# A change to a kernel

A Trainium2 kernel in raw Bass. Each change is traced through the code before it is run; then its result is given, and at the end why.

## The inputs

From the reference program:

~~~python
D_MODEL = 1024
BATCH = 1
SEQ = 256
DEPTH = 2
MLA_HEADS = 8
MLA_NOPE = 64
MLA_ROPE = 32
MLA_QK = MLA_NOPE + MLA_ROPE
MLA_V = 64
Q_LORA = 384
KV_LORA = 256
ROPE_THETA = 10000.0
Q_BLOCK = 128
MLA_WIDTH = MLA_HEADS * MLA_V
HG_HEADS = 4
HG_DK = 128
HG_DV = 128
HG_CHUNK = 32
HG_KW = HG_HEADS * HG_DK
HG_WIDTH = HG_HEADS * HG_DV
D_FF = -(-8 * D_MODEL // (3 * 256)) * 256
NORM_EPS = 1e-6
IN_SPLITS = (Q_LORA, KV_LORA, MLA_ROPE, HG_KW, HG_KW, HG_WIDTH, HG_WIDTH, D_MODEL, D_MODEL)
D_IN = sum(IN_SPLITS)
HEAD_DIM = 64
N_ATTN_HEADS = 8
N_KV_HEADS = 2
GQA_GROUP = N_ATTN_HEADS // N_KV_HEADS
ATTN_WIDTH = N_ATTN_HEADS * HEAD_DIM
KV_WIDTH = N_KV_HEADS * HEAD_DIM
ROPE_DIM = HEAD_DIM // 4
ROPE_THETA_2 = 500000.0
DILATED_PATTERNS = ((128, 1), (512, 4), (2048, 16))
ATTN_BLOCK = 128
SSM_HEAD_DIM = 64
SSM_HEADS = 16
SSM_INNER = SSM_HEADS * SSM_HEAD_DIM
SSM_GROUPS = 2
D_STATE = 128
CONV_WIDTH = 4
CHUNK = 128
CONV_CH = SSM_INNER + 2 * SSM_GROUPS * D_STATE
def setup_inputs(seed=0):
    out = dict(first_inputs(seed))
    for name, value in second_inputs(seed + 1).items():
        if name != "x":
            out[name + "_2"] = value
    return out
def setup_inputs(seed=0):
    import zlib
    import numpy as np
    out = dict(_drawn_inputs(seed))
    spreads = {}
    factors = {'mla_norm_cq': 8.0,
     'mla_norm_ckv': 8.0,
     'mla_q_norm': 8.0,
     'mla_k_norm': 8.0,
     'hg_out_norm': 3.833,
     'conv_b_2': 5.426,
     'ssm_norm_2': 14.013,
     'norm_ffn_2': 3.865,
     'final_norm_2': 8.146}
    for name, (base, spread) in spreads.items():
        noise = np.random.default_rng([zlib.crc32(name.encode()), seed]).standard_normal(out[name].shape)
        drawn = base * np.exp(spread * noise) if base else spread * noise
        out[name] = __import__('jax').numpy.asarray(drawn.astype(out[name].dtype))
    for name, factor in factors.items():
        out[name] = (out[name] * factor).astype(out[name].dtype)
    return out
~~~

## The kernel

This version passes the check below. Parts that the changes do not touch are left out, as marked.

~~~python
import math
from contextlib import ExitStack
import numpy as np
import concourse.bass as bass
from concourse import mybir
F32 = mybir.dt.float32
F32R = mybir.dt.float32r
I32 = mybir.dt.int32
U8 = mybir.dt.uint8
ALU = mybir.AluOpType
ACT = mybir.ActivationFunctionType
AX = mybir.AxisListType
P = 128
T = 256
NT = T // P
D = 1024
KD = D // P
# ... lines 18 to 21 left out
RING = 6
SLOT = 1024
QL, KVL, RA = 384, 256, 32
HA, NOPE, DQK, DV = 8, 64, 96, 64
# ... lines 26 to 30 left out
SH, SP, SI, SN = 16, 64, 1024, 128
# ... lines 32 to 41 left out
class Progress:
# ... lines 43 to 45 left out
        self.k, self.layer = 0, None
    def begin(self, layer):
        self.layer = layer
    def mark(self, name=None):
        self.k += 1
        if name is not None:
            self.table[self.layer, name] = self.k
        return self.sem, 1
# ... lines 54 to 57 left out
    def of(self, what, g):
        return self.sem, (self.old[what, g] if self.old else 1)
    def at(self, layer, name):
        return self.sem, (self.old[layer, name] if self.old else 1)
    def now(self, layer):
        return self.sem, self.k
# ... lines 64 to 144 left out
        self.slot_no, self.turn, self.before, self.pair, self.pair_turn = {}, {}, {}, {}, {}
# ... lines 146 to 219 left out
BASE, SLOTS = {}, []
for _layer in LAYERS:
    BASE[_layer] = len(SLOTS)
# ... lines 223 to 229 left out
def build(nc, A, out, table):
    ctx = ExitStack()
    with ctx:
        def sb(name, shape, dt=F32):
            return ctx.enter_context(nc.sbuf_tensor(name, shape, dt))
        def sem(name):
            return ctx.enter_context(nc.semaphore(name))
        x = sb("x", [P, NT, D])
        h_both = sb("h_both", [P, KD, 2, T], F32R)
        h_hi, h_lo = h_both[:, :, 0, :], h_both[:, :, 1, :]
# ... lines 240 to 242 left out
        w_hi = sb("w_hi", [P, RING, SLOT], F32R)
        w_lo = sb("w_lo", [P, RING, SLOT], F32R)
        gains = sb("gains", [P, D])
        gcol = sb("gcol", [P, 2, KD])
        gqk = sb("gqk", [P, 2])
        const = sb("const", [P, C_END])
        masks = sb("masks", [P, 6, 32], U8)
        lbs = sb("lbs", [P, 2, HG])
        lbw = sb("lbw", [P, 16])
        lbc = sb("lbc", [P, 2, HG])
        small = sb("small", [P, 208])
        halves = sb("halves", [P, 2])
        epsilons = sb("epsilons", [P, 32])
        ssm = sb("ssm", [P, 352])
        rows = sb("rows", [P, P])
        conv = sb("conv", [P, 60])
        arena = sb("arena", [P, 26112])
        csT = sb("csT", [P, T], F32R)
        head_row = sb("head_row", [P, SH], F32R)
        acc = [ctx.enter_context(nc.psum_tensor(f"acc{i}", [P, 512], F32)) for i in range(4)]
        misc_all = ctx.enter_context(nc.psum_tensor("misc", [P, 4, 512], F32))
        misc = [misc_all[:, i, :] for i in range(4)]
        ident = const[:, C_ID:C_ID + P]
        tri = const[:, C_TRI:C_TRI + P]
        stat = {"h": (h_hi, h_lo), "st": (st_hi, st_lo)}
        def carve(at, *shape):
            v = arena[:, at:at + int(np.prod(shape))]
            names = "abcd"[:len(shape)]
            if len(shape) == 1:
                return v
            return v.rearrange(f"p ({' '.join(names)}) -> p {' '.join(names)}",
                               **{c: s for c, s in zip(names[1:], shape[1:])})
        hrow = carve(0, NT, D)
        xdump = carve(2048, NT, D)
# ... lines 277 to 285 stand in the diff
        X = carve(4096, 2, 1024)
        zq = carve(6144, NT, 512)
        zf = carve(7168, NT, 512)
        vh = carve(8192, NT, 512)
        sg = carve(9216, NT, 512)
        QK = carve(10240, NT, 16, DQK)
        hQ, hK, hP, hR = (carve(18432 + 1024 * i, 1024) for i in range(4))
        AT = carve(22528, HG, 3, P)
        near = carve(10240, HG, NT, 32)
        odd = carve(7168, 1024)
        twice = carve(3584, 2, 11264)[:, :, 3584:4608]
        sq = carve(14336, 2, 16, DQK)
        hdump = carve(14336, NT, HG, DK)
        zqkv = carve(4096, NT, 512 + KVD)
        xd = carve(5664, NT, XBC)
        xs = carve(5664, NT, SI)
        zs = carve(8736, NT, SI)
        xc = carve(13344, 12, T + TAPS - 1)
        cv = carve(16452, 12, T)
        cbm = carve(19524, 2, 384)
        Ex = (carve(20292, 2, 384), carve(21060, 2, 384), carve(22852, 2, 384))
        ys = carve(2048, NT, SI)
        qkT = (carve(14336, 16, T), carve(10784, HB // 2 + 1, T))
        va = (carve(13312, NT, HA, DV), zqkv[:, :, 640:768].rearrange("p t (h d) -> p t h d", h=HKV))
        Sx = ([carve(at, 512) for at in (24064, 24576, 6144, 6656)], [carve(21828 + 512 * i, 512) for i in range(4)])
        PTx = (carve(25088, 2, 512), carve(23876, 2, 512))
        oh = carve(7168, NT, 512)
        rope = (carve(24064, 4, 16, 16), carve(24900, 4, NT * 10, 8))
        prm = ssm[:, 0:48]
        dt_u, dt_m, dt_v, dt_a = (ssm[:, 48 + 32 * i:80 + 32 * i] for i in range(4))
        ea = ssm[:, 176:192]
        cs = ssm[:, 192:240]
        ncx = ssm[:, 240:256]
# ... lines 319 to 325 left out
        PE, AC, DV_, PO = (Progress(nc, ctx, n, table) for n in
                           ("tensor_steps", "scalar_steps", "vector_steps", "gpsimd_steps"))
# ... lines 328 to 355 left out
        def bc(ap, shape):
            return ap.to_broadcast(shape)
# ... lines 358 to 365 left out
        def _(sp):
            def x_half(half):
                cols = slice(half * 512, half * 512 + 512)
                sp.dma_start(x[:, :, cols], A["x"][:, cols].rearrange("(t p) d -> p t d", p=P)).then_inc(x_in[half], 16)
# ... lines 370 to 396 left out
            def freed(g):
                if g == RING:
                    others()
                if g >= RING:
                    sp.wait_ge(*DV_.of("lo", g - RING))
            def ffn_load(layer, s, kind, i, q):
                block, l = layer
                suffix = "_2" if block else ""
                g = BASE[layer] + s
# ... lines 406 to 417 left out
            def layer_loads(layer):
                block, l = layer
                o = ORD[block]
                for s, (name, i) in enumerate(o.slot_of):
                    c = o.chunks[name]
                    k0, nk = c.slots[i]
                    g = BASE[layer] + s
# ... lines 425 to 454 left out
        def _(pe):
# ... lines 456 to 459 left out
            def low(dst, st, k, t, rhs, last):
# ... lines 461 to 467 left out
            def run_slot(layer, name, i):
# ... lines 469 to 472 left out
                g = BASE[layer] + s
# ... lines 474 to 487 left out
                for kk in range(nk):
# ... lines 489 to 493 left out
                    for t in range(NT):
                        at = kk * c.ncols
                        cells.append((acc[2 * o.pair[name] + t][:, 0:c.ncols], st, tile, t, i == 0 and kk == 0,
                                      i == len(c.slots) - 1 and kk == nk - 1,
                                      w_hi[:, g % RING, at:at + c.ncols], w_lo[:, g % RING, at:at + c.ncols]))
                def sweep(cells, normed):
                    pe.wait_ge(*AC.of("hi", g))
# ... lines 501 to 506 left out
                    pe.wait_ge(*DV_.of("lo", g))
# ... lines 508 to 513 left out
                    for dst, st, tile, t, first, last, hi, lo in cells:
                        mm = low(dst, st, tile, t, hi, last)
                    return mm
                if (name, i) in LAST_SLOTS:
                    sweep(cells[0::2], ())
                    mm = sweep(cells[1::2], ())
                else:
                    mm = sweep(cells, ())
                mm.then_inc(*PE.slot("used", g))
# ... lines 523 to 540 left out
            def scores(layer, g):
# ... lines 542 to 544 left out
                for i, hd in enumerate(heads):
                    mm = pe.matmul(b[:, i * keys:(i + 1) * keys], qk[0:DQK, hd, nq * P:(nq + 1) * P],
                                   qk[0:DQK, HB + hd, 0:keys], start=True, stop=True)
                mm.then_inc(*PE.mark(f"S{g}"))
            def paired_scores(layer, g):
# ... lines 550 to 552 left out
                for i in range(n):
                    pair = first_head(1, g) + i
                    for half in range(2):
                        rows_ = slice(DB * half, DB * half + DB)
                        mm = pe.matmul(banks[half][:, i * keys:(i + 1) * keys], qkT[1][rows_, pair, nq * P:(nq + 1) * P],
                                       qkT[1][rows_, HB // 2, 0:keys], start=True, stop=True)
                        last.append(mm)
                last[-2].then_inc(*PE.mark(f"S{g}"))
                last[-1].then_inc(*PE.mark(f"S{g + 1}"))
            def weigh(layer, g):
# ... lines 563 to 569 left out
                for j, n in enumerate(groups):
                    for m in range(pairs):
                        cols = slice((j * pairs + m) * P, (j * pairs + m + 1) * P)
                        for k in range(nk):
                            for u in range(2):
                                i = 2 * m + u
                                at = (i * nk + k) * P
                                mm = pe.matmul(b[64 * u:64 * u + 64, cols],
                                               va[block][:, k, (first_head(block, n) + i) // per_kv, :],
                                               PTx[block][:, n % 2, at:at + P], start=(k == 0), stop=(k == nk - 1))
                mm.then_inc(*PE.mark(f"O{g}"))
# ... lines 581 to 618 left out
            def shared_a(layer, name, kind, i):
# ... lines 620 to 634 left out
                elif kind == "G":
# ... lines 636 to 640 left out
                    for n in range(HG * NT // 2 if i < 2 else HG * NT):
                        tile = n * P
                        for r in range(4 if i < 6 else 2):
                            own = slice(tile + 32 * r, tile + 32 * r + 32)
                            out_ = b[32 * r:32 * r + 32, n * 32:n * 32 + 32]
                            if i < 2:
                                own = slice(own.start + i * 512, own.stop + i * 512)
                                mm = pe.matmul(b[32 * r:32 * r + 32, n * 64:n * 64 + 64], hK[:, own],
                                               twice[:, :, own], start=True, stop=True)
                            elif i < 6:
                                mm = pe.matmul(out_, keys[:, own], queries[:, own], start=True, stop=True)
                            elif i == 6:
                                left, right = (slice(tile + 64 * r + 32 * u, tile + 64 * r + 32 * u + 32) for u in range(2))
                                mm = pe.matmul(b[64 * r:64 * r + 32, n * 32:n * 32 + 32], keys[:, left],
                                               queries[:, right], start=True, stop=True)
                            else:
                                mm = pe.matmul(b[32 * r:32 * r + 32, n * 64:n * 64 + 64], keys[:, own],
                                               queries[:, tile + 64:tile + P], start=True, stop=True)
                    mm.then_inc(*PE.mark(name))
                elif name == "GX":
                    pe.wait_ge(*DV_.at(layer, "X8"))
                    b = bank_of(layer, name)
                    for hd in range(HG):
                        mm = pe.matmul(b[:, hd * P:(hd + 1) * P], X[:, 0, hd * T:hd * T + P],
                                       X[:, 0, hd * T + P:hd * T + T], start=True, stop=True)
                    mm.then_inc(*PE.mark(name))
                elif kind == "oH":
# ... lines 668 to 671 left out
                    for hd in range(HG):
                        cols = slice(hd * P, (hd + 1) * P)
                        if i == 0:
                            mm = pe.matmul(b[:, cols], AT[:, hd, 0, :], vh[:, 0, cols], start=True, stop=True)
                        else:
                            pe.matmul(b[:, cols], AT[:, hd, 2, :], vh[:, 0, cols], start=True, stop=False)
                            mm = pe.matmul(b[:, cols], AT[:, hd, 1, :], vh[:, 1, cols], start=False, stop=True)
                    mm.then_inc(*PE.mark(name))
# ... lines 680 to 690 left out
            def shared_b(layer, name, kind, i):
# ... lines 692 to 713 left out
                elif name == "cs":
# ... lines 715 to 718 left out
                    pe.matmul(b[:, 32:48], bc(tri[:, P - 1:P], [P, P]), dt_a[:, 0:16], start=True, stop=True)
                    for t in range(NT):
                        for r0 in (0, 32):
                            mm = pe.matmul(b[r0:r0 + 32, 64 + t * P:64 + (t + 1) * P], ssm[:, 144 + 16 * t:176 + 16 * t],
                                           tri, start=True, stop=True)
                    mm.then_inc(*PE.mark(name))
                elif kind == "cr":
# ... lines 726 to 730 left out
                    for k in range(2):
                        for u in range(2):
                            hd = 2 * (i + k) + u
                            mm = pe.matmul(banks[k][:, u * T:(u + 1) * T], bc(head_row[:, hd:hd + 1], [P, P]),
                                           csT[:, :], start=True, stop=True)
                        mm.then_inc(*PE.mark(f"cr{i + k}"))
                elif kind == "y":
# ... lines 738 to 741 left out
                    for u in range(2):
                        hd = 2 * i + u
                        E = Ex[PAIRS.index(i) % 3][:, u, :]
                        cols = slice(hd * SP, (hd + 1) * SP)
                        pe.matmul(b[:, u * SP:(u + 1) * SP], E[:, 0:P], xs[:, 0, cols], start=True, stop=True)
                        at = P + u * SP
                        pe.matmul(b[:, at:at + SP], E[:, P:2 * P], xs[:, 0, cols], start=True, stop=False)
                        mm = pe.matmul(b[:, at:at + SP], E[:, 2 * P:3 * P], xs[:, 1, cols], start=False, stop=True)
                    mm.then_inc(*PE.mark(name))
# ... lines 751 to 754 left out
                else:
                    raise ValueError(name)
            def feed_forward(layer):
                o = ORD[layer[0]]
                base = BASE[layer] + o.ffn0
                def gate_up(g):
                    pe.wait_ge(*DV_.at(layer, "wo0.t1"))
                    banks = acc[2 * o.pair["wo0"]:2 * o.pair["wo0"] + 2]
                    for q in range(4):
                        if q == 1:
                            shared(layer, "mT2")
                            shared(layer, "mT3")
                        cells = [(banks[t][:, :], 2 * q + kk, t, q == 0 and kk == 0, q == 3 and kk == 1,
                                  slice(kk * 512, kk * 512 + 512)) for kk in range(2) for t in range(NT)]
                        r = (g + q) % RING
                        pe.wait_ge(*AC.of("hi", g + q))
                        pe.wait_ge(*AC.at(layer, f"hi.mT{q}"))
                        for dst, tile, t, first, last, cols in cells:
                            high(dst, stat["h"], tile, t, w_hi[:, r, cols], first)
                        pe.wait_ge(*DV_.of("lo", g + q))
                        for dst, tile, t, first, last, cols in cells:
                            cross(dst, stat["h"], tile, t, w_lo[:, r, cols])
                        pe.wait_ge(*DV_.at(layer, f"mT{q}"))
                        for dst, tile, t, first, last, cols in cells:
                            mm = low(dst, stat["h"], tile, t, w_hi[:, r, cols], last)
                        mm.then_inc(*PE.slot("used", g + q))
                def gate_up_turned(g, behind, between=None):
                    pe.wait_ge(*DV_.at(layer, behind))
                    for q in range(4):
                        if between is not None and q == 2:
                            between()
                        cells = [(misc[n], 2 * q + kk, slice(kk * 512 + n * P, kk * 512 + n * P + P))
                                 for kk in range(2) for n in range(4)]
# ... lines 788 to 798 stand in the diff
                    spare = acc[2 * o.pair["wo1"]:2 * o.pair["wo1"] + 2]
                    pe.wait_ge(*DV_.at(layer, "wo1.t1"))
                    pe.wait_ge(*PO.at(layer, "r.mT"))
                    for t in range(NT):
                        c = RS + M_Y + t
                        tr = pe.transpose(spare[1][:, t * P:(t + 1) * P], bc(small[:, c:c + 1], [P, P]), ident)
                    tr.then_inc(*PE.mark("r_row"))
                    pe.wait_ge(*DV_.at(layer, "f0"))
                    for kk in range(2):
                        for t in range(NT):
                            at = kk * T + t * P
                            tr = pe.transpose(spare[0][:, at:at + P], f_act[:, t, kk * P:(kk + 1) * P], ident)
                    tr.then_inc(*PE.mark("fT0"))
                def down_cells(g, i, halves, tiles=range(NT)):
                    q = (g - base) % 2
                    return [(acc[2 * half + t][:, :], q + 2 * (i % 2), t, i == 0 and q == 0,
                             i == 10 and q == 1, slice(half * 512, half * 512 + 512))
                            for half in halves for t in tiles]
                def down_sweep(g, i, cells, first_use=False):
                    r = g % RING
                    pe.wait_ge(*AC.of("hi", g))
                    if first_use:
                        pe.wait_ge(*AC.at(layer, f"fT{i}"))
                    for dst, tile, t, first, last, cols in cells:
                        high(dst, stat["st"], tile, t, w_hi[:, r, cols], first)
                    pe.wait_ge(*DV_.of("lo", g))
                    for dst, tile, t, first, last, cols in cells:
                        cross(dst, stat["st"], tile, t, w_lo[:, r, cols])
                    if first_use:
                        pe.wait_ge(*DV_.at(layer, f"fT{i}"))
                    for dst, tile, t, first, last, cols in cells:
                        mm = low(dst, stat["st"], tile, t, w_hi[:, r, cols], last)
                    return mm
                def down(g, i):
                    for q in range(2):
                        down_sweep(g + q, i, down_cells(g + q, i, range(2)), q == 0).then_inc(*PE.slot("used", g + q))
                def last_rows(g):
                    for t in range(NT):
                        down_sweep(g, 10, down_cells(g, 10, (0,), (t,)), t == 0)
                        down_sweep(g + 1, 10, down_cells(g + 1, 10, (0,), (t,))).then_inc(*PE.mark(f"x_half{t}"))
                        mm = down_sweep(g, 10, down_cells(g, 10, (1,), (t,)))
                        if t:
                            mm.then_inc(*PE.slot("used", g))
                        mm = down_sweep(g + 1, 10, down_cells(g + 1, 10, (1,), (t,)))
                        mm.then_inc(*(PE.slot("used", g + 1) if t else PE.mark("x_row0")))
                def last_down(g):
                    down_sweep(g, 10, down_cells(g, 10, (0,)), True)
                    down_sweep(g + 1, 10, down_cells(g + 1, 10, (0,))).then_inc(*PE.mark("x_half"))
                    down_sweep(g, 10, down_cells(g, 10, (1,))).then_inc(*PE.slot("used", g))
                    down_sweep(g + 1, 10, down_cells(g + 1, 10, (1,), (0,))).then_inc(*PE.mark("x_tile"))
                    if layer != LAYERS[-1]:
                        after = LAYERS[LAYERS.index(layer) + 1]
                        PE.begin(after)
                        shared(after, "nT0")
                        shared(after, "nT1")
                        PE.begin(layer)
                    down_sweep(g + 1, 10, down_cells(g + 1, 10, (1,), (1,))).then_inc(*PE.slot("used", g + 1))
                g = base
                gate_up(g)
                gate_up_turned(g + 4, "mT3", between=turn_first)
                pe.wait_ge(*DV_.at(layer, "r_row"))
                pe.wait_ge(*DV_.at(layer, "fT0"))
# ... lines 861 to 867 stand in the diff
                if layer == LAYERS[-1]:
                    last_rows(g + 6)
                else:
                    last_down(g + 6)
            for layer in LAYERS:
                PE.begin(layer)
                for item in ORD[layer[0]].plan:
                    if item[0] == "slot":
                        run_slot(layer, item[1], item[2])
                    elif item[1].startswith("pad"):
                        continue
                    elif item[1] not in ("mT2", "mT3") and (item[1] not in ("nT0", "nT1") or layer == LAYERS[0]):
                        shared(layer, item[1])
                feed_forward(layer)
        @block_.scalar
        def _(act):
            split = [0]
            def split_until(layer, n):
                n = min(BASE[layer] + n, TOTAL)
                for g in range(split[0], n):
                    act.wait_ge(*landed_at(g))
                    if g >= RING:
                        act.wait_ge(*PE.of("used", g - RING))
                    w = words(g)
                    act.activation(w_hi[:, g % RING, 0:w], w_raw[:, g % RING, 0:w], ACT.Copy)\
                        .then_inc(*AC.slot("hi", g))
                split[0] = max(split[0], n)
            def wait_bank(layer, name):
                split_until(layer, ORD[layer[0]].before["misc", name] + LOOK)
                act.wait_ge(*PE.at(layer, name))
                return misc[ORD[layer[0]].turn[name] % 4]
            def wait_product(layer, name):
# ... lines 900 to 902 left out
                act.wait_ge(*PE.of("used", BASE[layer] + end - 1))
                pair = o.pair[name]
                return acc[2 * pair], acc[2 * pair + 1]
            def operand(layer, name):
                where, tile, n, scale = OPERANDS[layer[0]][name]
                b = wait_bank(layer, name)
                act.activation(stat[where][0][:, tile:tile + n, :], b[:, 0:n * T].rearrange("p (k t) -> p k t", k=n),
                               ACT.Copy, scale=scale).then_inc(*AC.mark(f"hi.{name}"))
            def norm_operand(layer, name):
# ... lines 912 to 922 left out
                for k in range(2):
                    act.activation(h_hi[:, 2 * i + k, :], b[:, k * T:(k + 1) * T], ACT.Copy,
# ... lines 925 to 937 left out
                split_until(layer, ORD[block].before["misc", f"S{g}"] + LOOK)
                act.wait_ge(*DV_.at(layer, f"S{g}"))
                n, keys = (4, P) if g < 2 else (2, T)
                for i in range(n):
                    v = Sx[block][g % 4][:, i * keys:(i + 1) * keys]
                    c = (g % 4) * 4 + i
                    r = RS + M_QK + 16 * t + h0 + i
                    scale = small[:, r:r + 1] if block == 0 else float(DB) ** -0.5
                    e = act.activation(v, v, ACT.Exp, scale=scale, bias=small[:, 144 + c:145 + c],
                                       accum_out=small[:, 160 + c:161 + c])
                    e.then_inc(*AC.mark(f"p{g}"))
            def turned_weights(layer, g):
                b = wait_bank(layer, f"PT{g}")
                if g >= 2:
                    act.wait_ge(*PE.at(layer, f"O{g - 2 if layer[0] == 0 else (g - 2) // 2 * 2}"))
                act.activation(PTx[layer[0]][:, g % 2, :], b[:, :], ACT.Copy).then_inc(*AC.mark(f"PT{g}"))
            def weighed(layer, g):
                tile, step, n, t = weighed_cells(layer[0], g)
                b = wait_bank(layer, f"O{g}")
                act.activation(st_hi[:, tile:tile + step * (n - 1) + 1:step, t * P:(t + 1) * P],
                               b[:, 0:n * P].rearrange("p (k q) -> p k q", k=n), ACT.Copy).then_inc(*AC.mark(f"hi.O{g}"))
            def feed_forward(layer):
                o = ORD[layer[0]]
                def silu_first(s):
                    split_until(layer, s + 3 + LOOK)
                    act.wait_ge(*PE.of("used", BASE[layer] + s + 3))
                    act.wait_ge(*PO.at(layer, "r.mT"))
                    for t in range(NT):
                        act.activation(f_silu[:, t, :], acc[2 * o.pair["wo0"] + t][:, 0:FW], ACT.Silu,
                                       scale=inv(layer, "y", t)).then_inc(*AC.mark(f"f0.t{t}"))
                    split_until(layer, s + 4 + LOOK)
                    act.wait_ge(*PE.at(layer, "fT0"))
                    act.activation(st_hi[:, 0:2, :].rearrange("p k t -> p (k t)"), acc[2 * o.pair["wo1"]][:, :],
# ... lines 971 to 980 stand in the diff
                    act.activation(f_silu, f_gate, ACT.Silu).then_inc(*AC.mark(f"f{i}"))
                    act.wait_ge(*DV_.at(layer, f"f{i}"))
                    at = 2 * (i % 2)
                    act.activation(st_hi[:, at:at + 2, :], f_act, ACT.Copy).then_inc(*AC.mark(f"fT{i}"))
                s = o.ffn0
                silu_first(s)
                silu_turned(s + 4, 1)
                s += 10
                for i in range(2, FSTEPS):
                    silu_turned(s, i)
                    s += 6
                split[0] = max(split[0], BASE[layer] + o.slots)
            def copy_product(layer, name, dst, func=ACT.Copy, rms=None):
                banks = wait_product(layer, name)
                n = ORD[layer[0]].chunks[name].ncols
                for t in range(NT):
                    scale = 1.0 if rms is None else inv(layer, rms, t)
                    act.activation(dst(t), banks[t][:, 0:n], func, scale=scale).then_inc(*AC.mark(f"{name}.t{t}"))
            def body_a(layer):
                act.wait_ge(*norms_at(layer))
                for i in range(4):
                    norm_operand(layer, f"nT{i}")
                if layer == LAYERS[0]:
                    split_until(layer, 4)
                    act.wait_ge(x_in[0], 16)
                    act.wait_ge(x_in[1], 16)
                squares(layer, "nT")
                split_until(layer, LOOK + 1)
                if layer == LAYERS[0]:
                    act.wait_ge(shifted, 1)
                    act.activation(lbw[:, 0:8], lbw[:, 0:8], ACT.Exp).then_inc(lb_exp, 1)
                act.wait_ge(*par_at(layer))
                act.wait_ge(*PO.at(layer, "r.nT"))
                for i in range(2):
                    copy_product(layer, f"mla{i}", lambda t: zm[:, t, 336 * i:336 * i + 336], rms="x")
                act.wait_ge(*AC.now(layer))
                for t in range(NT):
# ... lines 1018 to 1022 left out
                    act.wait_ge(*AC.now(layer))
# ... lines 1024 to 1030 left out
                for i in range(2):
                    banks = wait_product(layer, f"ukv{i}")
                    for t in range(NT):
                        kv = banks[t][:, :].rearrange("p (h e) -> p h e", h=4)
                        act.activation(QK[:, t, 8 + 4 * i:12 + 4 * i, 0:NOPE], kv[:, :, 0:NOPE], ACT.Copy)\
                            .then_inc(*AC.mark())
                        act.activation(va[0][:, t, 4 * i:4 * i + 4, :], kv[:, :, NOPE:NOPE + DV], ACT.Copy)\
                            .then_inc(*AC.mark(f"ukv{i}.t{t}"))
                for t in range(NT):
                    src = zm[:, t, QL + KVL:].rearrange("p (a d) -> p a d", a=1)
                    act.activation(QK[:, t, 8:16, NOPE:DQK], bc(src, [P, 8, RA]), ACT.Copy).then_inc(*AC.mark("kpe"))
                act.wait_ge(*AC.now(layer))
# ... lines 1043 to 1046 left out
                for i in range(2):
                    b = wait_bank(layer, f"hqT{i}")
                    act.activation(hQ[:, 512 * i:512 * i + 512], b[:, :], ACT.Copy).then_inc(*AC.mark(f"hqT{i}"))
# ... lines 1050 to 1056 left out
                for t in range(NT):
                    act.activation(zq[:, t, :], banks[t][:, :], ACT.Copy, scale=inv(layer, "x", t))\
# ... lines 1059 to 1061 left out
                for i in range(8):
                    b = wait_bank(layer, f"qkT{i}")
                    act.activation(qkT[0][0:DQK, 2 * i:2 * i + 2, :].rearrange("p h t -> p (h t)"), b[0:DQK, :],
                                   ACT.Copy, scale=gqk[0:DQK, i // 4:i // 4 + 1]).then_inc(*AC.mark(f"qkT{i}"))
                copy_product(layer, "gate0", lambda t: gate[:, t, 0:512], ACT.Tanh, "x/2")
                for i in range(8):
# ... lines 1068 to 1076 left out
                    if i == 6:
                        act.wait_ge(*DV_.at(layer, "G5"))
                        for r in range(4):
                            own = slice(32 * r, 32 * r + 32)
                            act.activation(AT[own, :, 0:2, own], near[own, :, :, :], ACT.Copy).then_inc(*AC.mark())
# ... lines 1082 to 1086 left out
                act.activation(AT[:, :, 2, :], b[:, :].rearrange("p (h q) -> p h q", h=HG), ACT.Copy)\
# ... lines 1088 to 1102 left out
            def body_b(layer):
# ... lines 1104 to 1112 left out
                for t in range(NT):
                    act.activation(paired[:, t, :, :, :], banks[t][:, :].rearrange("p (g h d) -> p h g d", g=2, h=HB // 2),
                                   ACT.Copy, scale=inv(layer, "x", t)).then_inc(*AC.mark(f"q.t{t}"))
                copy_product(layer, "kd", lambda t: zqkv[:, t, 512:512 + KVD], rms="x")
                for i in range(5):
                    b = wait_bank(layer, f"qkT{i}")
                    act.activation(qkT[1][:, i, :], b[:, 0:T], ACT.Copy).then_inc(*AC.mark(f"qkT{i}"))
                def mixed(i):
                    copy_product(layer, f"xb{i}", lambda t: xd[:, t, 512 * i:512 * i + 512], rms="x")
                def channels(i):
                    b = wait_bank(layer, f"xT{i}")
                    act.activation(xc[:, 2 * i:2 * i + 2, TAPS - 1:], b[:, :].rearrange("p (k t) -> p k t", k=2),
                                   ACT.Copy).then_inc(*AC.mark())
# ... lines 1126 to 1135 left out
                def turned_states(i):
# ... lines 1137 to 1139 left out
                    act.activation(xs[:, t, 512 * half:512 * half + 512], b[:, :], ACT.Copy)\
# ... lines 1141 to 1148 left out
                def decays(hp):
# ... lines 1150 to 1154 left out
                    E = Ex[j % 3]
# ... lines 1156 to 1190 left out
                act.wait_ge(*AC.now(layer))
# ... lines 1192 to 1201 left out
                act.wait_ge(*PE.of("used", BASE[layer] + ORD[1].chunk_end("z0") - 1))
# ... lines 1203 to 1233 left out
            act.activation(early[:, :], halves[:, 0:1], ACT.Copy).then_inc(loaded_table, 1)
# ... lines 1235 to 1248 left out
            def final_row(t):
                act.wait_ge(fin_r, t + 1)
                act.wait_ge(fin_gain, t + 1)
                act.activation(hrow[:, t, 0:512], hrow[:, t, 0:512], ACT.Copy, scale=small[:, RS + t:RS + t + 1])\
# ... lines 1253 to 1260 left out
        def _(dve):
            split = [0]
            def split_until(layer, n):
                n = min(BASE[layer] + n, TOTAL)
                for g in range(split[0], n):
                    dve.wait_ge(*AC.of("hi", g))
                    w = words(g)
                    dve.tensor_tensor(w_lo[:, g % RING, 0:w], w_raw[:, g % RING, 0:w],
                                      w_hi[:, g % RING, 0:w].bitcast(F32), ALU.subtract)\
# ... lines 1270 to 1275 left out
            def wait_product(layer, name):
# ... lines 1277 to 1279 left out
                dve.wait_ge(*PE.of("used", BASE[layer] + end - 1))
# ... lines 1281 to 1291 left out
            def norm_operand(layer, name):
# ... lines 1293 to 1299 left out
                for k in range(2):
                    dve.scalar_tensor_tensor(out=h_lo[:, 2 * i + k, :], in0=b[:, k * T:(k + 1) * T],
                                             scalar=gcol[:, kind == "mT", 2 * i + k:2 * i + k + 1],
                                             in1=h_hi[:, 2 * i + k, :].bitcast(F32), op0=ALU.mult,
                                             op1=ALU.subtract).then_inc(*DV_.mark(name))
            def row_max(layer, g):
# ... lines 1306 to 1313 left out
                dve.tensor_tensor(v, b[:, :].rearrange("p (h k) -> p h k", h=n), bc(bias, [P, n, keys]), ALU.add)\
                    .then_inc(*DV_.mark(f"Sread{g}"))
                c = (g % 4) * 4
                dve.wait_ge(*DV_.now(layer))
                dve.tensor_reduce(small[:, 128 + c:128 + c + n], v, AX.X, ALU.max).then_inc(*DV_.mark())
                dve.wait_ge(*DV_.now(layer))
# ... lines 1320 to 1327 left out
            def normal_weights(layer, g):
# ... lines 1329 to 1332 left out
                dve.wait_ge(*DV_.now(layer))
                v = Sx[block][g % 4].rearrange("p (h k) -> p h k", h=n)
                r = small[:, 176 + c:176 + c + n].rearrange("p (h a) -> p h a", a=1)
                dve.tensor_tensor(v, v, bc(r, [P, n, keys]), ALU.mult).then_inc(*DV_.mark(f"pn{g}"))
# ... lines 1337 to 1343 left out
            def rotate(layer, x1, x2, cos, sin, scratch, name):
# ... lines 1345 to 1347 left out
                dve.wait_ge(*DV_.now(layer))
# ... lines 1349 to 1389 left out
                                           ALU.mult))
                ang = dt_u[:, 0:16]
                magic = 1.5 * 2.0 ** 23
                tau_parts = (6.28125, 0.0019350051879882812, 3.019916050561733e-07)
                for dst, quarter in ((angs, 0.0), (wrap, 0.25)):
                    link(dve.tensor_scalar(turns_, ang, 1.0 / (2.0 * math.pi), quarter, ALU.mult, ALU.add))
                    link(dve.tensor_scalar(turns_, turns_, magic, None, ALU.add))
                    link(dve.tensor_scalar(turns_, turns_, -magic, None, ALU.add))
                    link(dve.tensor_copy(dst, ang))
                    for part in tau_parts:
                        link(dve.scalar_tensor_tensor(out=dst, in0=turns_, scalar=-part, in1=dst, op0=ALU.mult,
                                                      op1=ALU.add))
                    if quarter:
                        link(dve.tensor_scalar(dst, dst, math.pi / 2, None, ALU.add))
                    last = dve.tensor_scalar(dst, dst, 3.1415925, -3.1415925, ALU.min, ALU.max)
                    if quarter:
                        last.then_inc(angles_in, 1)
                    else:
                        link(last)
            def feed_forward(layer):
                o = ORD[layer[0]]
                def gated_first(s):
                    split_until(layer, s + 3 + LOOK)
                    for t in range(NT):
                        dve.wait_ge(*AC.at(layer, f"f0.t{t}"))
                        dve.tensor_tensor(f_act[:, t, :], acc[2 * o.pair["wo0"] + t][:, FW:2 * FW], f_silu[:, t, :],
                                          ALU.mult).then_inc(*DV_.mark("f0"))
                    split_until(layer, s + 4 + LOOK)
                    dve.wait_ge(*PE.at(layer, "r_row"))
                    dve.tensor_copy(r_row, acc[2 * o.pair["wo1"] + 1][:, 0:T]).then_inc(*DV_.mark("r_row"))
                    dve.wait_ge(*AC.at(layer, "fT0"))
                    hi, lo = (v[:, 0:2, :].rearrange("p k t -> p (k t)") for v in stat["st"])
                    dve.tensor_tensor(lo, acc[2 * o.pair["wo1"]][:, :], hi.bitcast(F32), ALU.subtract)\
# ... lines 1423 to 1439 stand in the diff
                    dve.tensor_tensor(lo, f_act, hi.bitcast(F32), ALU.subtract).then_inc(*DV_.mark(f"fT{i}"))
                s = o.ffn0
                gated_first(s)
                gated_turned(s + 4, 1)
                s += 10
                for i in range(2, FSTEPS):
                    gated_turned(s, i)
                    s += 6
                    if layer == LAYERS[0] and i == 5:
                        rope_angles()
                if layer == LAYERS[-1]:
                    dve.wait_ge(*PE.at(layer, "x_half0"))
                    scaled_residual(layer, [(0, 0, acc[0])], ["x_ffn0"])
                    dve.wait_ge(*PE.at(layer, "x_row0"))
                    scaled_residual(layer, [(1, 0, acc[2])], ["x_ffn2"])
                    dve.wait_ge(*PE.at(layer, "x_half1"))
                    scaled_residual(layer, [(0, 1, acc[1])], ["x_ffn1"])
                    row_sum(0)
                    dve.wait_ge(*PE.of("used", BASE[layer] + o.slots - 1))
                    scaled_residual(layer, [(1, 1, acc[3])], ["x_ffn3"])
                    return
                dve.wait_ge(*PE.at(layer, "x_half"))
                scaled_residual(layer, [(0, t, acc[t]) for t in range(NT)], ["x_ffn0", "x_ffn1"])
                dve.wait_ge(*PE.at(layer, "x_tile"))
                scaled_residual(layer, [(1, 0, acc[2])], ["x_ffn2"])
                if layer != LAYERS[-1]:
                    after = LAYERS[LAYERS.index(layer) + 1]
                    DV_.begin(after)
                    norm_operand(after, "nT0")
                    DV_.begin(layer)
                dve.wait_ge(*PE.of("used", BASE[layer] + o.slots - 1))
                scaled_residual(layer, [(1, 1, acc[3])], ["x_ffn3"])
                if layer != LAYERS[-1]:
# ... lines 1473 to 1488 left out
            def body_a(layer):
# ... lines 1490 to 1522 left out
                for hd in range(HG):
                    cols = slice(hd * T, (hd + 1) * T)
                    lb, om = lbs[:, l, hd:hd + 1], lbc[:, l, hd:hd + 1]
                    dve.tensor_scalar(hP[:, cols], hP[:, cols], om, lb, ALU.mult, ALU.add).then_inc(*DV_.mark())
                    dve.tensor_scalar(hK[:, cols], hK[:, cols], om, None, ALU.mult).then_inc(*DV_.mark())
                dve.memset(hR[:, :], 1.0).then_inc(*DV_.mark("X0"))
                split_until(layer, end + LOOK + 4)
                dve.wait_ge(*DV_.now(layer))
                level(layer, 1)
                for t in range(NT):
                    split_until(layer, end + LOOK + 4 + 2 * t)
                    for u in range(2):
                        v = QK[:, t, 8 * u:8 * u + 8, NOPE:DQK]
                        g = gains[:, G_QK + DQK * u + NOPE:G_QK + DQK * (u + 1)].rearrange("p (a d) -> p a d", a=1)
                        dve.tensor_tensor(v, v, bc(g, [P, 8, DQK - NOPE]), ALU.mult).then_inc(*DV_.mark())
                    dve.wait_ge(*DV_.now(layer))
                    cos, sin = (bc(const[:, c0 + 16 * t:c0 + 16 * t + 16].rearrange("p (a d) -> p a d", a=1),
# ... lines 1540 to 1543 left out
                    dve.wait_ge(*DV_.now(layer))
# ... lines 1545 to 1547 left out
                    dve.scalar_tensor_tensor(out=QK[:, t, HA:, :], in0=QK[:, t, HA:, :], scalar=float(DQK) ** -0.5,
                                             in1=bc(r, [P, HA, DQK]), op0=ALU.mult, op1=ALU.mult)\
# ... lines 1550 to 1555 left out
                for rows_, cols in ((slice(64, P), slice(0, 64)), (slice(32, 64), slice(0, 32)), (slice(96, P), slice(64, 96))):
                    dve.memset(AT[rows_, :, 0:2, cols], 0.0).then_inc(*DV_.mark())
                for i in range(8):
# ... lines 1559 to 1574 left out
                    if i < 6:
                        dve.tensor_copy(lbw[:, 0:1], b[:, 0:1]).then_inc(*DV_.mark())
                        dve.wait_ge(*DV_.now(layer))
                    if i < 2:
# ... lines 1579 to 1581 left out
                        dve.copy_predicated(out=half, mask=bc(own, [P, 4, 32]), data=both[:, :, 1, :])\
                            .then_inc(*DV_.mark())
                        dve.wait_ge(*DV_.now(layer))
                        dve.copy_predicated(out=half, mask=bc(pairs, [P, 4, 32]), data=both[:, :, 0, :])\
                            .then_inc(*DV_.mark(f"G{i}"))
                    elif i < 6:
                        m = masks[:, i, :].rearrange("p (a q) -> p a q", a=1)
                        dve.copy_predicated(out=cells, mask=bc(m, [P, HG * NT, 32]),
                                            data=b[:, 0:256].rearrange("p (a q) -> p a q", q=32))\
                            .then_inc(*DV_.mark(f"G{i}"))
                    elif i == 6:
                        for rows_, cols in ((slice(0, 32), slice(32, 64)), (slice(64, 96), slice(96, P))):
                            dve.tensor_copy(AT[rows_, :, 0:2, cols],
# ... lines 1595 to 1600 left out
                    dve.wait_ge(*DV_.now(layer))
# ... lines 1602 to 1604 left out
                for t in range(NT):
# ... lines 1606 to 1609 left out
                    dve.tensor_tensor(oh[:, t, :].rearrange("p (h d) -> p h d", h=HG),
                                      b[:, :].rearrange("p (h d) -> p h d", h=HG), bc(r, [P, HG, DK]), ALU.mult)\
                        .then_inc(*DV_.mark(f"oH{t}"))
                    dve.wait_ge(*DV_.now(layer))
# ... lines 1614 to 1625 left out
                for i in range(2):
                    gated_sum("pb", i, D)
                    dve.wait_ge(*DV_.now(layer))
# ... lines 1629 to 1640 left out
            def body_b(layer):
# ... lines 1642 to 1657 left out
                cos, sin = (bc(v.rearrange("p (t a d) -> p t a d", t=NT, a=1), [P, NT, 10, 8]) for v in (cosb, sinb))
# ... lines 1659 to 1661 left out
                def convolve(i):
                    split_until(layer, ORD[1].before["misc", f"xT{i}"] + LOOK)
                    dve.wait_ge(*AC.at(layer, f"xT{i}"))
                    for tap in range(3):
                        if tap:
                            dve.wait_ge(*DV_.now(layer))
# ... lines 1668 to 1672 left out
                def exponents(hp):
# ... lines 1674 to 1680 left out
                    dve.tensor_tensor(diagonal, b[:, :].rearrange("p (u t q) -> p u t q", u=2, t=NT),
                                      bc(own, [P, 2, NT, P]), ALU.min).then_inc(*DV_.mark(f"cr{hp}"))
# ... lines 1683 to 1701 left out
                dve.tensor_tensor(v3[0], zqkv[:, :, 768:768 + SH], bc(one_row, [P, NT, 16]), ALU.add).then_inc(*DV_.mark())
                dve.wait_ge(*DV_.now(layer))
                dve.tensor_scalar(dt_a, dt_u, -1.0, None, ALU.mult).then_inc(*DV_.mark())
                dve.wait_ge(*DV_.now(layer))
# ... lines 1706 to 1711 left out
                dve.wait_ge(*DV_.now(layer))
                ea3 = bc(ea.rearrange("p (a h) -> p a h", a=1), [P, NT, 16])
# ... lines 1714 to 1721 left out
                dve.wait_ge(*DV_.now(layer))
                low = csT[32:64, :]
                dve.tensor_tensor(low, b[32:64, 64:64 + T], low.bitcast(F32), ALU.subtract)\
                    .then_inc(*DV_.mark("csT"))
                dve.wait_ge(*AC.at(layer, "log_dt"))
                dve.wait_ge(*DV_.now(layer))
                dve.tensor_tensor(dt_v, dt_v, cs[:, 0:32], ALU.subtract).then_inc(*DV_.mark())
                dve.wait_ge(*DV_.now(layer))
# ... lines 1730 to 1739 left out
                def head_pair_out(hp):
                    dve.wait_ge(*PE.at(layer, f"y{hp}"))
                    b = misc[ORD[1].turn[f"y{hp}"] % 4]
                    for u in range(2):
                        hd = 2 * hp + u
                        cols = slice(hd * SP, (hd + 1) * SP)
                        src = b[:, 0:T].rearrange("p (t c) -> p t c", t=NT)[:, :, u * SP:(u + 1) * SP]
                        dve.scalar_tensor_tensor(out=ys[:, :, cols], in0=xs[:, :, cols],
                                                 scalar=prm[:, 32 + hd:33 + hd], in1=src, op0=ALU.mult, op1=ALU.add)\
                            .then_inc(*DV_.mark(f"y{hp}"))
                def weighted_decays(hp):
                    E = Ex[PAIRS.index(hp) % 3]
# ... lines 1752 to 1754 left out
                    dve.tensor_tensor(E, E, bc(g, [P, 2, 384]), ALU.mult).then_inc(*DV_.mark(f"M{hp}"))
                def times_silu(g):
                    dve.wait_ge(*DV_.now(layer))
# ... lines 1758 to 1818 left out
        def _(pool):
            def inverse_rms(layer, col, n, name, eps):
                pool.tensor_tensor(small[:, RS + col:RS + col + n], small[:, col:col + n],
                                   epsilons[:, 16 * eps:16 * eps + n], ALU.add).then_inc(*PO.mark())
                pool.wait_ge(*PO.now(layer))
                pool.tensor_tensor(small[:, RS + col:RS + col + n], small[:, RS + col:RS + col + n],
                                   small[:, 192:192 + n], ALU.pow).then_inc(*PO.mark(name))
            def decay(layer, i):
# ... lines 1827 to 1830 left out
                pool.tensor_tensor(R[:, :, 0, :], R[:, :, 0, :], bc(D1[:, :, 1, h - 1:h], [P, n, h]), ALU.mult)\
                    .then_inc(*PO.mark())
                pool.wait_ge(*PO.now(layer))
                pool.tensor_tensor(D1[:, :, 1, :], D1[:, :, 1, :], bc(D1[:, :, 0, h - 1:h], [P, n, h]), ALU.mult)\
                    .then_inc(*PO.mark(f"D{i}"))
            def body_a(layer):
                pool.wait_ge(*AC.at(layer, "ms.nT"))
                inverse_rms(layer, M_X, 2, None, 0)
                pool.wait_ge(*PO.now(layer))
# ... lines 1840 to 1849 left out
                for t in range(NT):
# ... lines 1851 to 1853 left out
                    pool.tensor_tensor(v, v, bc(g, [P, HG, DK]), ALU.mult).then_inc(*PO.mark("sgg"))
# ... lines 1855 to 1882 left out
def constants():
# ... lines 1884 to 1887 left out
    rows, low = np.arange(P)[:, None], np.float32(-1e30)
    scale_b = float(DB) ** -0.5
    for tile, at, keys in ((0, 0, P), (1, P, T)):
        delta = (rows + tile * P) - np.arange(keys)[None, :]
        const[:, C_BIASA + at:C_BIASA + at + keys] = np.where(delta >= 0, 0.0, low)
        times = sum(((delta >= 0) & (delta <= w) & (delta % d == 0)).astype(int)
                    for w, d in ((128, 1), (512, 4), (2048, 16)))
        const[:, C_BIASB + at:C_BIASB + at + keys] = np.where(
            times > 0, np.log(np.maximum(times, 1)) / scale_b, low)
# ... lines 1897 to 1941 left out
~~~

## The check

Each version is built for the chip and then run in the instruction-level simulator with its race detector on. The run must end, and the outputs must be finite and agree with the reference within bounds. A version can fail by a data race, a semaphore race, a deadlock, NaN or inf, wrong values, a read of memory that it has not written, or a refusal by the build. The simulator fills memory that was never written with NaN and refuses most reads of bytes that still belong to an earlier tile.

## Change 1, to the kernel above

~~~diff
--- before.py
+++ after.py
@@ -277,9 +277,7 @@
         warm = carve(8192, P)
         f_silu = carve(4096, NT, FW)
         f_act = carve(4608, NT, FW)
-        f_low = (carve(5120, 2, T), carve(5632, 2, T))
         f_gate = carve(6144, 2, T)
-        f_up = carve(6656, 2, T)
         r_row = carve(7168, T)
         gate = carve(0, NT, 2048)
         zm = carve(4096, NT, 672)
@@ -788,11 +786,11 @@
                         r = (g + q) % RING
                         pe.wait_ge(*AC.of("hi", g + q))
                         for bank, tile, cols in cells:
-                            pe.matmul(bank[:, :], w_hi[:, r, cols], h_both[:, tile, :, :].rearrange("p u t -> p (u t)"),
-                                      start=tile == 0, stop=False)
+                            pe.matmul(bank[:, 0:T], w_hi[:, r, cols], h_hi[:, tile, :], start=tile == 0, stop=False)
+                            pe.matmul(bank[:, 0:T], w_hi[:, r, cols], h_lo[:, tile, :], start=False, stop=False)
                         pe.wait_ge(*DV_.of("lo", g + q))
                         for bank, tile, cols in cells:
-                            mm = pe.matmul(bank[:, T:2 * T], w_lo[:, r, cols], h_hi[:, tile, :], start=False,
+                            mm = pe.matmul(bank[:, 0:T], w_lo[:, r, cols], h_hi[:, tile, :], start=False,
                                            stop=tile == KD - 1)
                         mm.then_inc(*PE.slot("used", g + q))
                 def turn_first():
@@ -861,7 +859,7 @@
                 down(g + 8, 0)
                 g += 10
                 for i in range(2, FSTEPS):
-                    gate_up_turned(g, f"up{i - 1}")
+                    gate_up_turned(g, f"f{i - 1}")
                     down(g + 4, i - 1)
                     g += 6
                 g -= 6
@@ -971,10 +969,6 @@
                                    ACT.Copy).then_inc(*AC.mark("fT0"))
                 def silu_turned(s, i):
                     split_until(layer, s + 4 + LOOK)
-                    act.wait_ge(*PE.of("used", BASE[layer] + s + 3))
-                    for u in range(2):
-                        act.activation(f_low[u], misc_all[:, 2 * u:2 * u + 2, T:2 * T], ACT.Copy)\
-                            .then_inc(*AC.mark(f"low{i}.{u}"))
                     if i < FSTEPS - 1:
                         split_until(layer, s + 5 + LOOK)
                     act.wait_ge(*DV_.at(layer, f"gate{i}"))
@@ -1423,17 +1417,13 @@
                         .then_inc(*DV_.mark("fT0"))
                 def gated_turned(s, i):
                     split_until(layer, s + 4 + LOOK)
-                    dve.wait_ge(*AC.at(layer, f"low{i}.0"))
-                    dve.tensor_tensor(f_gate, misc_all[:, 0:2, 0:T], f_low[0], ALU.add).then_inc(*DV_.mark())
-                    dve.wait_ge(*AC.at(layer, f"low{i}.1"))
-                    dve.tensor_tensor(f_up, misc_all[:, 2:4, 0:T], f_low[1], ALU.add).then_inc(*DV_.mark(f"up{i}"))
-                    dve.wait_ge(*DV_.now(layer))
-                    dve.tensor_tensor(f_gate, f_gate, bc(r_row.rearrange("p (a t) -> p a t", a=1), [P, 2, T]),
+                    dve.wait_ge(*PE.of("used", BASE[layer] + s + 3))
+                    dve.tensor_tensor(f_gate, misc_all[:, 0:2, 0:T], bc(r_row.rearrange("p (a t) -> p a t", a=1), [P, 2, T]),
                                       ALU.mult).then_inc(*DV_.mark(f"gate{i}"))
                     if i < FSTEPS - 1:
                         split_until(layer, s + 5 + LOOK)
                     dve.wait_ge(*AC.at(layer, f"f{i}"))
-                    dve.tensor_tensor(f_act, f_up, f_silu, ALU.mult).then_inc(*DV_.mark(f"f{i}"))
+                    dve.tensor_tensor(f_act, misc_all[:, 2:4, 0:T], f_silu, ALU.mult).then_inc(*DV_.mark(f"f{i}"))
                     dve.wait_ge(*AC.at(layer, f"fT{i}"))
                     at = 2 * (i % 2)
                     hi, lo = (v[:, at:at + 2, :] for v in stat["st"])
~~~

### Trace

1. The diff, hunk by hunk.
 - Hunk 1 drops `f_low` (arena 5120 to 6143) and `f_up` (6656 to 7167). `f_silu`, `f_act`, `f_gate` (6144 to 6655) and `r_row` (7168 to 7423) stay.
 - Hunk 2, in `gate_up_turned`: three products now go into columns 0:T of each `misc` bank.
 - Hunk 3: PE's release for turned steps 2 and later moves from `up{i-1}` to `f{i-1}`.
 - Hunk 4: ScalarE loses the wait on `used` and two copies, with marks `low{i}.0` and `low{i}.1`.
 - Hunk 5: VectorE waits on PE `used` itself, loses two adds, the mark `up{i}` and `dve.wait_ge(*DV_.now(layer))`, and reads `misc_all` in the gate multiply and the `f_act` multiply.

2. Does the accumulation still give the right sum? At q=0, kk=0, n=0, tile is 0, so the hi matmul has `start=True` on misc[0]. The lo matmul into the same columns follows with `start=False`. At q=1, tiles 2 and 3 add. At q=3, kk=1, tile is 7 and the `w_lo` matmul has `stop=True`. Only one group is open per bank, so no second clear removes its bits; the Trainium skill's PSUM page says that such a clear would cost a partial sum. The sum is w_hi·h_hi + w_hi·h_lo + w_lo·h_hi, formerly added from two halves. The value is right.

3. Are the operands legal and shaped alike? `misc_all[:, 2:4, 0:T]` is [P, 2, 256]. `gated_first` reads `FW:2 * FW` from a 512-column bank, and f_silu to f_act spans 512 words, so FW is 256 and `f_silu` matches. Each VectorE multiply has one PSUM input and one SBUF input, within that engine's limit. Both outputs are in SBUF.

4. Can PE overwrite `misc` while it is read? For i=2, PE waits on `f1`. That mark follows both the gate read and the `misc_all[:, 2:4]` read, and the counting semaphore requires every earlier mark. For a middle i=5, `f4` does the same. After i=10, `last_down` or `last_rows` first waits on AC `fT10`, and ScalarE reached that after DV `f10`. ScalarE no longer reads these banks. The bank-conflict suspicion closes.

5. Can the later release deadlock? Step i=1 has s=4. VectorE reaches `f1` after `split_until(9 + LOOK)`, whose last slot is 8+LOOK, and ScalarE's split of it waits for used slot 2+LOOK. PE finishes slots 4 to 7 and down slots 8, 9 before it waits on `f1`. At i=2, s=10, the last needed use is 8+LOOK, and PE has finished through 15. LOOK's line is left out, but any lookahead up to the ring's six slots closes. `down(g + 4, i - 1)` needs `fT{i-1}`, which does not depend on the new gate_up. No cycle is seen.

6. Which orders did the removed ScalarE waits supply? ScalarE waits on `gate{i}` before Silu, and VectorE posts that after `used`. For i=2, `f_gate` is overwritten after VectorE waited on AC `f1` and `fT1`, so the earlier Silu read is finished. For i=1, AC `fT0` has been waited on. `f_silu` is overwritten after `gate{i}`, which counts past `f{i-1}`, the last reader. These close.

7. Which orders did the removed VectorE wait supply? It covered `f_gate`, which no longer needs it: the gate multiply takes PSUM directly. It also stood before the read of `r_row`. That row is written by VectorE:
 `dve.tensor_copy(r_row, acc[2 * o.pair["wo1"] + 1][:, 0:T]).then_inc(*DV_.mark("r_row"))`
 and first read by the gate multiply of i=1, also on VectorE. Does another wait cover this write?

8. Candidates for i=1, in queue order.
 - `dve.wait_ge(*AC.at(layer, "fT0"))`: ScalarE waited on PE `fT0`. In `turn_first` PE marked `r_row`, then waited on DV `f0`, transposed and marked `fT0`. DV `f0` is before the copy, so the copy is not in the chain.
 - The `fT0` subtract lies between the two but nothing waits on its mark before the multiply.
 - `dve.wait_ge(*PE.of("used", BASE[layer] + s + 3))`, s=4: slot base+7, q=3 of the first turned step. PE's `pe.wait_ge(*DV_.at(layer, "r_row"))` stands after the whole `gate_up_turned` call, so slot 7's increment does not carry it.

9. Do weight splits carry it? PE at q=3 waits on lo of slot base+7. Before the copy VectorE ran `split_until(layer, s + 4 + LOOK)` with s=0, covering slots through 3+LOOK. With LOOK at least 4, lo of slot 7 precedes the copy. LOOK's value is left out; `split_until(layer, 4)` followed by `split_until(layer, LOOK + 1)` in ScalarE's `body_a` suggests at least 4, since the second would otherwise do nothing on the first layer. The splits before the multiply wait on ScalarE hi through slot 7+LOOK, hence used 1+LOOK and landing after lo 1+LOOK. Those uses are at most slot 7, and those lo splits precede the copy. No such chain includes the `r_row` mark.

10. Is queue order enough? The Trainium skill's VectorE page says the drain does not make a same-engine read after write safe without a semaphore. It also says that one intervening VectorE op removed the stale read measured on the chip, and here the `fT0` subtract intervenes, so stale values are unlikely. That observation is not a semaphore order, however. In `row_max` and the `G` steps the kernel puts a `DV_.now` wait between dependent VectorE instructions. At i=2 the row is covered: PE waited on DV `r_row` before slot 8, and VectorE then follows PE's later `used`. The exposed read is at i=1, in each layer.

11. Weighing: arithmetic, shapes, bank release and slot progress hold. The one gap is the first gate multiply reading `r_row` with no printed wait that covers its writer; the lost `DV_.now` did that incidentally. The forecast is a data race on `r_row`, with doubt about the unseen LOOK and how the detector treats an instruction pair separated on one queue.

Verdict before the run: it fails with a data race (chance of passing: 30 in 100).

### Result

The version failed with a data race.

~~~text
RaceCondition: Single-core race (core 0)
READ(arena) without proper synchronization with prior op WRITE(arena) which is DVE instruction #249, but this READ is only synchronized with DVE instructions through #247.
Prior Instruction I-14653 : DVE TensorCopy wait:S[tensor_steps]>=127 out=[dt.float32@arena_set+7168:[[26112, 128], [1, 256]]] in=[dt.float32@acc3_set:[[512, 128], [1, 256]]]  update:S[vector_steps]++1
Current Instruction I-14665 : DVE TensorTensor wait:S[tensor_steps]>=130 out=[dt.float32@arena_set+6144:[[26112, 128], [1, 512]]] in=[dt.float32@misc_set:[[2048, 128], [512, 2], [1, 256]], dt.float32@arena_set+7168:[[26112, 128], [0, 2], [1, 256]]] op=AluOpType.mult  update:S[vector_steps]++1
~~~

## Trying a fix

Steps 7 to 10 found it: DVE #249, the TensorCopy to arena+7168, writes `r_row`, and the current TensorTensor reads it, ordered only through #247. Its tensor_steps>=130 wait does not carry the copy. The multiply needs a wait on the DV mark `r_row`.

~~~diff
--- before.py
+++ after.py
@@ -1419,4 +1419,5 @@
                     split_until(layer, s + 4 + LOOK)
                     dve.wait_ge(*PE.of("used", BASE[layer] + s + 3))
+                    dve.wait_ge(*DV_.at(layer, "r_row"))
                     dve.tensor_tensor(f_gate, misc_all[:, 0:2, 0:T], bc(r_row.rearrange("p (a t) -> p a t", a=1), [P, 2, T]),
                                       ALU.mult).then_inc(*DV_.mark(f"gate{i}"))
~~~

The wait names the copy's own mark, so the multiply is ordered after the write in each layer. VectorE posts that mark earlier on the same queue, so no deadlock arises, and no mark count changes. `f_gate`, `f_silu`, `f_act` and the `misc` banks stay ordered by the `used`, `gate`, `f` and `fT` waits. The remaining risk is a second race that the first stop hid, in the left-out code or over the narrowed banks. Chance of passing: 88 in 100.

The patched version passed the check.

The run confirms that a wait on the copy's mark closes the reported race, and it showed no second one; the patched version was not run on a chip. The patch cures the fault and keeps the whole change, giving up no overlap of the two instructions that correct order allowed. For i of 2 and more the wait is redundant, since PE's `r_row` wait already carries the copy. No other printed place needs mending.

## Why change 1 failed

The rule, from the message and the Trainium skill's VectorE page, is that queue order does not make a same-engine read after write safe. Before the change, the `DV_.now` wait after the adds counted every earlier VectorE mark, the copy's included. On a chip harm is unlikely: that page reports that one intervening VectorE op removes the stale read, and the `fT0` subtract intervenes. This pair was not run on a chip.

The trace in hindsight. The forecast was right. Steps 7 and 8 decided it, and they hold. The slot numbers recount correctly: 8+LOOK and 2+LOOK at i=1, 14+LOOK less six at i=2, and 3+LOOK and 7+LOOK in step 9. Steps 5 and 9 leaned on the unprinted LOOK, and step 9's "at least 4" is an inference. The result settles that no split chain orders the copy and that the detector objects although other VectorE work intervenes. The patched version's pass supports the arithmetic, bank release and absence of deadlock in steps 2 to 6.

To carry over. When a same-engine wait is removed because its obvious producer is gone, list every earlier read and write that its count covered, and find for each later access that conflicts with one of them another wait, or an explicit drain, that covers it.
